# A change to a kernel

A Trainium2 kernel in raw Bass. Each change is traced through the code before it is run; then its result is given, and at the end why.

## The inputs

From the reference program:

~~~python
D_MODEL = 2048
BATCH = 1
SEQ = 256
DEPTH = 1
N_DN_HEADS = 8
DN_HEAD_DIM = 128
DN_WIDTH = N_DN_HEADS * DN_HEAD_DIM
N_FOURIER_GROUPS = 8
FOURIER_GROUP_DIM = 128
FOURIER_WIDTH = N_FOURIER_GROUPS * FOURIER_GROUP_DIM
CONV_WIDTH = 5
CHUNK = 64
D_FF = 4 * D_MODEL
N_BRANCHES = 2
EPS = 1e-6
SPLIT_SIZES = (DN_WIDTH, DN_WIDTH, DN_WIDTH, DN_WIDTH, FOURIER_WIDTH, 4 * N_DN_HEADS, N_BRANCHES * D_MODEL)
IN_WIDTH = int(sum(SPLIT_SIZES))
SPLIT_POINTS = tuple(int(s) for s in np.cumsum(SPLIT_SIZES)[:-1])
N_MEM = 256
BRANCH_W = 1024
N_BRANCH = 3
CHUNK_2 = 128
SG_GROUPS = 8
SG_GROUP_W = BRANCH_W // SG_GROUPS
SSM_GROUP_W = 16
SSM_GROUPS = BRANCH_W // SSM_GROUP_W
SSM_STATE = 64
XA_HEADS = 4
XA_HEAD_DIM = BRANCH_W // XA_HEADS
N_IN = 7 * BRANCH_W + N_BRANCH * D_MODEL
DT_MIN = 1e-3
DT_MAX = 1e-1
EIG_CLIP = 1e-4
_drawn_inputs = setup_inputs
def setup_inputs(seed=0):
    out = dict(first_inputs(seed))
    for name, value in second_inputs(seed + 1).items():
        if name != "x":
            out[name + "_2"] = value
    return out
def setup_inputs(seed=0):
    import zlib
    import numpy as np
    out = dict(_drawn_inputs(seed))
    spreads = {}
    factors = {'g_mix': 3.306,
     'g_dn_head': 6.559,
     'mem_norm_g_2': 8.0,
     'sg_ln_g_2': 30.955,
     'sg_ln_b_2': 200.0,
     'ssm_a_re_2': 64.0,
     'ssm_a_im_2': 24.024,
     'ssm_log_dt_2': 27.656,
     'ssm_b_re_2': 33.912,
     'ssm_b_im_2': 34.272,
     'ssm_c_re_2': 32.52,
     'ssm_c_im_2': 34.688,
     'glu_w_2': 25.193,
     'glu_b_2': 200.0,
     'g_mlp': 8.0,
     'sg_b_2': 5.139,
     'ssm_d_2': 3.3}
    for name, (base, spread) in spreads.items():
        noise = np.random.default_rng([zlib.crc32(name.encode()), seed]).standard_normal(out[name].shape)
        drawn = base * np.exp(spread * noise) if base else spread * noise
        out[name] = __import__('jax').numpy.asarray(drawn.astype(out[name].dtype))
    for name, factor in factors.items():
        out[name] = (out[name] * factor).astype(out[name].dtype)
    return out
~~~

## The kernel

This version passes the check below. Parts that the changes do not touch are left out, as marked.

~~~python
from contextlib import ExitStack
import numpy as np
import concourse.bass as bass
from concourse import mybir
F32 = mybir.dt.float32
F32R = mybir.dt.float32r
ALU = mybir.AluOpType
ACT = mybir.ActivationFunctionType
AX = mybir.AxisListType
P = 128
T = 256
NT = T // P
D = 2048
KD = D // P
W = 1024
KW = W // P
HD = 128
NW = 512
KU = 4
# ... lines 20 to 23 left out
EARLY = 2
EPS = 1e-6
NPIECE = 8
# ... lines 27 to 32 left out
    add = lambda name, n0, n1, units, by: c.extend((name, n, units, by) for n in range(n0, n1))
# ... lines 34 to 61 left out
CHUNKS = weight_chunks()
INDEX = {(c[0], c[1]): i for i, c in enumerate(CHUNKS)}
# ... lines 64 to 68 left out
def emptied(i, by):
    return EMPTIED[2 * i + (by == "dve")]
def end(name, n):
    return FIRST[INDEX[(name, n)] + 1]
# ... lines 73 to 121 left out
def schedule():
    s = {}
    put_at = lambda place, *step: s.setdefault(place, []).append(step)
    put = lambda slot, *step: put_at(2 * slot + 1, *step)
    f = end("w_f", 1)
    for part in range(4):
# ... lines 128 to 142 left out
        at = end("w_v", half)
# ... lines 144 to 151 left out
    at = 2 * end("w_gate_a", 3) - 1
    for part, place in enumerate((0, 2, 4, 6)):
        put_at(at + place, "heads_norm", part)
    for j in range(4):
        put_at(at + 8 + 2 * j, "heads_in", j)
    put(end("w_dn_up", 0), "load_x")
    for n in range(4):
        if n:
            put_at(0 if n == 1 else 2 * n - 3, "x_in", n)
# ... lines 161 to 168 stand in the diff
    put_at(8, "tables")
# ... lines 170 to 184 stand in the diff
            at = 2 * end("w_mlp_up", 2 * p + j) + 1
# ... lines 186 to 198 stand in the diff
    put(end("xa_wv", 1) + 4, "ssm_small", 1)
    for part in range(2, 11):
        put_at(2 * end("xa_wk", 1) - 2 + 2 * part, "ssm_small", part)
# ... lines 202 to 207 left out
        for part, place in enumerate((0, 2, 3, 5)):
# ... lines 209 to 213 left out
    for part in range(3):
# ... lines 215 to 246 left out
        self.count = 0
    def done(self, *names):
        self.count += 1
        for n in names:
            self.new[n] = (self.key, self.count)
        return 1
    def engine_of(self, name):
        return self.old[name][0] if self.old else "act"
    def at(self, *names):
        marks = [self.old[n] if self.old else ("act", 1) for n in names]
        assert len({key for key, _ in marks}) == 1, names
        return max(value for _, value in marks)
# ... lines 259 to 261 left out
KB = 1024
def build(nc, t_in, out, old, new):
    with ExitStack() as ctx:
        sem = lambda n: ctx.enter_context(nc.semaphore(n))
        base = -(-nc.sbuf_base // 64) * 64
        ctx.enter_context(nc.sbuf_tensor("arena", [P, 52984], F32))
        top = [0]
        def at(name, off, shape, dt=F32):
            return nc.alloc_sbuf_tensor_at(name, shape, dt, offset=base + off)
        def take(name, shape, dt=F32):
            n = int(np.prod(shape[1:])) * (2 if dt == mybir.dt.bfloat16 else 4)
            off = top[0]
            top[0] += -(-n // 64) * 64
            return at(name, off, shape, dt)
        raw = take("raw", [P, RAW, UE])
        w_lo = at("w_lo", 0, [P, RAW, UE], F32R)
# ... lines 278 to 283 stand in the diff
            b_hi.append(take(f"b{i}_hi", [P, KW, T], F32R))
            b_lo.append(take(f"b{i}_lo", [P, KW, T], F32R))
        b_raw = [at(f"b{i}_raw", bb + (16 * i + 8) * KB, [P, KW, T]) for i in range(2)]
        small = take("small", [P, NSMALL - 768])
        levels = take("levels", [P, 768], mybir.dt.bfloat16)
        ts = take("ts", [P, 2, NW])
# ... lines 290 to 293 left out
        cols = {}
# ... lines 295 to 334 left out
        x_rows = region("x_rows", 16, [P, NT, D])
        hidden = region("hidden", 0, [P, NT, W])
        mem_rows = region("mem_rows", 8, [P, D])
        m_hi = region("m_hi", 32, [P, KD, T], F32R)
        m_lo = region("m_lo", 48, [P, KD, T], F32R)
        m_raw = region("m_raw", 48, [P, KD, T])
        stage_b = at("stage_b", bb, [P, 4, NW])
        gain = at("gain", bb + 8 * KB, [P, D])
# ... lines 343 to 373 left out
        acc = ctx.enter_context(nc.psum_tensor("acc", [P, 2, NT, NW], F32))
        banks = ctx.enter_context(nc.psum_tensor("banks", [P, 4, NW], F32))
        spilled = nc.dram_tensor("spilled", [len(SPILLS), NT, P, NW], F32).ap()
        act_done, dve_done, pool_done, pe_done = (sem(f"{e}_done") for e in ("act", "dve", "pool", "pe"))
        done = {"act": act_done, "dve": dve_done, "pool": pool_done, "pe": pe_done}
        landed = [sem(f"landed{i}") for i in range(RAW)]
        hi_split, lo_split = sem("hi_split"), sem("lo_split")
        early_hi, early_lo = sem("early_hi"), sem("early_lo")
        quarter_landed = [sem(f"quarter_landed{k}") for k in range(KU)]
        pe_used = sem("pe_used")
        act_emptied, dve_emptied = sem("act_emptied"), sem("dve_emptied")
        spill_stored = [sem(f"spill_stored{i}") for i in range(RAW)]
        out_stored = sem("out_stored")
        loaded = {n: sem(f"loaded_{n}") for n in (
            "x_0", "x_1", "x_2", "x_3", "small", "rest", "w_sc", "level", "dft", "z", "gate0", "gate1", "x2", "mem", "g_final", "c",
            "u", "b_in", "av", "au", "ag", "ln_gb", "w_sg", "km", "vm", "xq", "xg",
            "glu_b", "bg", "post_g")}
# ... lines 391 to 398 left out
        def wide(ap, m):
            return ap.unsqueeze(2).broadcast_to([ap.shape[0], ap.shape[1], m])
# ... lines 401 to 422 left out
        def a_dst(kt, t):
# ... lines 424 to 426 left out
        def wide_jobs(rows, dst, mode, gains=None, ts_=range(NT), kts=KD):
            return [(rows_src(rows, t, kt), dst(kt, t), mode, gains and wide(gains[:, kt:kt + 4], P))
                    for kt in range(0, kts, 4) for t in ts_]
        RMS = {"x": 80, "mlp": 82, "pre": 84, "mem": 86, "final": 88, "out": 90}
        rms = lambda tag, t: st_[:, RMS[tag] + t:RMS[tag] + t + 1]
        pre_gain = st_[:, 124:140]
        A_FREE = {"heads": end("w_gate_a", 3), "mlp": end("w_dn_up", 3), "pre": end("w_mlp_up", 2 * NPIECE - 1)}
        JOBS = {
            "x": wide_jobs(x_rows, a_dst, "gain", cols["g_mix"]),
            "heads": [((lambda t, kt: lambda q: heads[:, t, kt + q, :])(t, kt), a_dst(kt, t), "gain",
                       cols["g_head"].unsqueeze(2).broadcast_to([P, 4, P]))
# ... lines 438 to 444 stand in the diff
                    a_dst(kt, t), "plain", None) for t in range(NT) for kt in (0, 4)],
# ... lines 446 to 451 stand in the diff
                return lambda k: (b_hi[k // KW][:, k % KW, :], b_lo[k // KW][:, k % KW, :])
            if name in ("w_fourier", "w_branch0"):
# ... lines 454 to 456 left out
            if name.startswith("w_mlp_down"):
# ... lines 458 to 461 left out
            first = KW if name == "w_branch1" else 0
# ... lines 463 to 479 left out
        def _(sp):
# ... lines 481 to 499 left out
            def load_gate(k):
                m = "w_gate_f" if k < 4 else "w_gate_a"
                if k < 2:
                    for n in (2, 3):
                        for t in range(NT):
                            sp.wait_ge(spill_stored[(2 * n + t) % RAW], spills_until("w_gate_a", n, t))
                elif k < 6:
                    sp.wait_ge(dve_emptied, emptied(INDEX[("w_fourier", k - 2)], "dve"))
                else:
                    sp.wait_ge(dve_done, me.at(f"w_dn_up{k - 6}.y"))
                load_spilled(gate_in[:, k % 2], m, k % 4, loaded[f"gate{k % 2}"])
            def load_x():
                sp.wait_ge(act_done, me.at("heads.hi"))
                sp.wait_ge(dve_done, me.at("heads.lo"))
                load(x_rows[:, :, :], t_in["x"].rearrange("t p n -> p t n"), loaded["x2"])
            def load_mem(t):
                if t == 0:
                    sp.wait_ge(pe_done, me.at("y.T"))
                else:
                    sp.wait_ge(dve_done, me.at("mem0.T"))
                    sp.wait_ge(dve_done, me.at("mem0.inv"))
                load(mem_rows[:, :], t_in["mem"][t], loaded["mem"])
            def load_g_final():
# ... lines 523 to 533 stand in the diff
                    sp.wait_ge(spill_stored[2 + t], spills_until("xa_wk", 1, t))
                load(b_in[:, :, :, :], t_in["b_in"], loaded["b_in"])
            def load_av():
                sp.wait_ge(pe_done, me.at("ssm16.y"))
                sp.wait_ge(dve_done, me.at("ssm15.DVE"))
                sp.wait_ge(pool_done, me.at("ssm15.POOL"))
# ... lines 540 to 543 left out
            def load_vm():
                sp.wait_ge(pe_done, me.at("km.T"))
                load_rows(vm, "xa_wv", loaded["vm"])
            def load_xq():
                sp.wait_ge(dve_done, me.at("sg.gated"))
                load_rows(xq_rows, "w2_xq", loaded["xq"])
            def load_xg():
                sp.wait_ge(act_done, me.at("xa3.out"))
                sp.wait_ge(pe_done, me.at("xa3.score"))
# ... lines 553 to 571 left out
            def store(i):
                k = SPILL_OF[i]
                for t in range(NT):
                    sp.wait_ge(act_emptied, emptied(i, "act") - NT + t + 1)
                    b = (NT * k + t) % RAW
                    src = stage_b if CHUNKS[i][0].startswith("xa_w") else stage
# ... lines 578 to 617 left out
        def _(act):
# ... lines 619 to 621 left out
            def split(n):
                act.wait_ge(landed[n % RAW], 16 * (n // RAW + (n % RAW > 0)))
                if n >= HIGH:
                    act.wait_ge(pe_used, n - HIGH + 1)
                act.activation(w_hi[:, n % HIGH, :], raw[:, n % RAW, :], ACT.Copy)\
                   .then_inc(hi_split, 1)
            def quarter(n, k):
                c = slice(k * NW, (k + 1) * NW)
                act.wait_ge(landed[n] if n else quarter_landed[k], 16)
                act.activation(w_hi[:, n, c], raw[:, n, c], ACT.Copy).then_inc(early_hi, 1)
            def job(tag, j):
                src, dst, mode, g = JOBS[tag][j]
                if mode == "plain":
                    act.wait_ge(pe_done, me.at(f"{tag}.{j}.T"))
                    act.activation(dst[0], four(bank_of(tag, j)), ACT.Copy)\
                        .then_inc(act_done, me.done(f"{tag}.{j}.hi", f"{tag}.hi"))
                    return
                k = ts_turn[0] % 2
                ts_turn[0] += 1
                act.wait_ge(dve_done, me.at(f"{tag}.{j}.tmp"))
                act.activation(dst[0], four(ts[:, k, :]), ACT.Copy)\
                    .then_inc(act_done, me.done(f"{tag}.{j}.hi", f"{tag}.hi"))
# ... lines 644 to 650 stand in the diff
                    .then_inc(act_done, me.done(f"hidden{p}.{j}.{t}.hi", f"hidden{p}.{j}.hi"))
            def mem_hi(t, n):
# ... lines 653 to 665 stand in the diff
                    quarter(n, 3)
            def heads_in(j):
                act.wait_ge(pe_used, A_FREE["heads"])
                job("heads", j)
# ... lines 670 to 673 left out
            def empty(i):
                name, n, _, by = CHUNKS[i]
                if by != "act":
                    return
                act.wait_ge(pe_used, FIRST[i + 1])
                norm = "x" if i <= INDEX[("w_gate_a", 3)] else "mlp" if name == "w_mlp_up" else \
                    "mem" if name.startswith("xa_w") else "pre"
                if n == 0:
# ... lines 682 to 684 left out
                    elif name == "w2_bx":
                        act.wait_ge(dve_done, me.at("pre.scale"))
                for t in range(NT):
                    src, func = acc[:, i % 2, t, :], ACT.Copy
                    if name == "w_f":
                        dst = f_rows[:, t, n * NW:(n + 1) * NW]
                    elif name in ("w_q", "w_k", "w_v"):
                        dst = qkv[:, ("w_q", "w_k", "w_v").index(name), t, :]
                        if n == 1 and name == "w_q" and t == 0:
                            act.wait_ge(pe_done, me.at("scan0.3.out.PE"))
                            act.wait_ge(dve_done, me.at("scan0.3.out.DVE"))
# ... lines 696 to 702 stand in the diff
                        if k >= RAW:
                            act.wait_ge(spill_stored[k % RAW], 16 * (k // RAW))
                    act.activation(dst, src, func, scale=rms(norm, t)).then_inc(act_emptied, 1)
            def tables():
                act.wait_ge(loaded["rest"], 16)
                act.wait_ge(loaded["w_sc"], 16)
                act.activation(flat(w_sc_hi[:, :, :]), w_sc[:, :], ACT.Copy).then_inc(act_done, me.done("w_sc.hi"))
                act.wait_ge(loaded["level"], 16)
                act.activation(levels[:, :], level_in[:, :], ACT.Copy).then_inc(act_done, me.done("levels"))
            def xo_in(j):
                act.wait_ge(pe_used, end("w2_gate2", 3))
# ... lines 714 to 758 left out
            def conv_silu(half, x):
# ... lines 760 to 762 left out
                dst = (qT, kT, convT)[x]
# ... lines 764 to 774 left out
            def conv_back(half, x):
                for t in range(NT):
                    act.wait_ge(pe_done, me.at(f"v{half}.T{t}"))
                    for c in range(2):
                        rs = slice(64 * c, 64 * c + 64)
                        act.activation(v_mix[rs, (t + c) % 2], four(bank_of(f"v{half}", t)[rs, :]), ACT.Copy)\
                            .then_inc(act_done, me.done(f"v{half}.rows{t}"))
# ... lines 782 to 793 left out
            def solve_y(half, n):
                for t in range(NT):
                    act.wait_ge(pe_done, me.at(f"solve{half}{t}{n}.Y"))
                    act.activation(per_chunk(t)[AXT], bank_of(f"solveY{half}{t}{n}", 0), ACT.Copy)\
                        .then_inc(act_done, me.done(f"solve{half}{t}{n}.Yc"))
            def scan_new(half, st):
                act.wait_ge(pe_done, me.at(f"scan{half}.{st}.new"))
                act.activation(v_new, bank_of(f"scanN{half}{st}", 0), ACT.Copy)\
                    .then_inc(act_done, me.done(f"scan{half}.{st}.vnew"))
# ... lines 803 to 809 stand in the diff
                    act.activation(T_(4), T_(1), ACT.Exp).then_inc(act_done, me.done())
                    act.activation(T_(5), T_(1), ACT.Tanh, scale=0.5).then_inc(act_done, me.done())
# ... lines 812 to 825 left out
            def gelu_turn():
# ... lines 827 to 829 left out
                act.activation(b_hi[1][:, :, :], uT[:, :, :], ACT.Copy).then_inc(act_done, me.done("gelu.hi"))
# ... lines 831 to 853 left out
            def glu_rest():
                act.wait_ge(dve_emptied, emptied(INDEX[("glu_w", 1)], "dve"))
                act.activation(flat(glu[:, :, :]), flat(glu[:, :, :]), ACT.Sigmoid)\
                    .then_inc(act_done, me.done("glu.sig"))
            steps = {"tables": tables, "scalars": scalars, "decays": decays, "fourier": fourier, "conv_in": conv_in, "conv_silu": conv_silu, "conv_root": conv_root,
                     "conv_back": conv_back, "decay": decay, "turn": turn, "solve_y": solve_y,
# ... lines 860 to 867 stand in the diff
                     "pre_root": lambda: root("pre", RMS["pre"], NT),
                     "hidden_square": hidden_square,
                     "ssm_small": ssm_small, "ssm_u": ssm_u, "ssm": ssm,
                     "sg_norm": lambda part: root("sgn", 64, NT) if part == 0 else None,
                     "sg_in": lambda j: job("sg", j), "gelu_turn": gelu_turn,
# ... lines 873 to 889 left out
        def _(pool):
# ... lines 891 to 1006 left out
        def _(dve):
# ... lines 1008 to 1014 left out
            def quarter(n, k):
                c = slice(k * NW, (k + 1) * NW)
                dve.wait_ge(early_hi, KU * n + k + 1)
                dve.tensor_tensor(w_lo[:, n, c], raw[:, n, c], w_hi[:, n, c].bitcast(F32), ALU.subtract)\
                    .then_inc(early_lo, 1)
            def job(tag, j, part=None):
                src, dst, mode, g = JOBS[tag][j]
                if mode == "plain":
                    dve.wait_ge(act_done, me.at(f"{tag}.{j}.hi"))
                    dve.tensor_tensor(dst[1], four(bank_of(tag, j)), dst[0].bitcast(F32), ALU.subtract)\
                        .then_inc(dve_done, me.done(f"{tag}.{j}.lo", f"{tag}.lo"))
                    return
                k = ts_turn[0] % 2
                if part != "lo":
                    ts_turn[0] += 1
                else:
                    k = j % 2
                if mode == "gain" and part != "lo":
                    if ts_user[k]:
                        dve.wait_ge(act_done, me.at(f"{ts_user[k]}.hi"))
                        if part == "tmp":
                            dve.wait_ge(dve_done, me.at(f"{ts_user[k]}.lo"))
                    dve.wait_ge(pe_done, me.at(f"{tag}.{j}.T"))
                    dve.tensor_tensor(four(ts[:, k, :]), four(bank_of(tag, j)), g, ALU.mult)\
                        .then_inc(dve_done, me.done(f"{tag}.{j}.tmp"))
                if part == "tmp":
                    return
                dve.wait_ge(act_done, me.at(f"{tag}.{j}.hi"))
                if mode == "gain":
                    dve.wait_ge(dve_done, me.here())
# ... lines 1045 to 1061 stand in the diff
                dve.tensor_tensor(lo, turned_rows, hi.bitcast(F32), ALU.subtract)\
                    .then_inc(dve_done, me.done(f"hidden{p}.{j}.lo"))
            def heads_in(j):
                dve.wait_ge(pe_used, A_FREE["heads"])
                job("heads", j)
            def stats_in(rows, n, base=0):
                for t, r in enumerate(rows):
                    o = base + 24 * t + 6 * n
                    dve.bn_stats(st_[:, o:o + 6], r[:, n * NW:(n + 1) * NW]).then_inc(dve_done, me.done())
# ... lines 1071 to 1087 left out
                dve.reciprocal(st_[:, out_:out_ + n], st_[:, out_:out_ + n]).then_inc(dve_done, me.done(tag + ".inv"))
            def rows_in(tag, n):
                if tag == "x":
# ... lines 1091 to 1106 stand in the diff
                    job(tag, 2 * n, "lo")
                    job(tag, 2 * n + 1, "lo")
# ... lines 1109 to 1115 stand in the diff
                job("x", 2 * n + 1, "tmp")
# ... lines 1117 to 1148 stand in the diff
                dve.wait_ge(dve_done, me.here())
                for n in (2 * h, 2 * h + 1):
                    o = 24 * t + 6 * n
                    dve.bn_stats(st_[:, o:o + 6], x_rows[:, t, n * NW:(n + 1) * NW]).then_inc(dve_done, me.done())
            def final_root():
                inverse("final", NT, 4, RMS["final"])
            def pre_root():
                inverse("pre", NT, 4, RMS["pre"])
                dve.wait_ge(act_done, me.at("pre.rinv"))
                c, f = RMS["pre"], RMS["final"]
                dve.tensor_tensor(st_[:, c:c + NT], st_[:, c:c + NT], st_[:, f:f + NT], ALU.mult)\
                    .then_inc(dve_done, me.done("pre.scale"))
            def empty(i):
                name, n, _, by = CHUNKS[i]
                if by != "dve":
                    return
                dve.wait_ge(pe_used, FIRST[i + 1])
                if name[:10] == "w_mlp_down" or name == "w_o":
                    dve.wait_ge(dve_emptied, emptied(i, "dve") - NT)
                cs = slice(n * NW, (n + 1) * NW)
                for t in range(NT):
                    src = acc[:, i % 2, t, :]
                    if name in ("w_fourier", "w_dn_up"):
# ... lines 1172 to 1174 left out
                        dst = y_rows[:, t, cs] if k < 4 else gate_in[:, k % 2, t, :]
# ... lines 1176 to 1388 left out
            def heads_norm(part):
                rows = lambda x: x[:, :, :, :].rearrange("p t h c -> p (t h) c")
# ... lines 1391 to 1605 left out
            def sg_norm(part):
                rows = [av[:, t, :] for t in range(NT)]
# ... lines 1608 to 1662 left out
            def xa_gate():
                dve.wait_ge(act_done, me.at("xa3.out"))
                dve.wait_ge(loaded["xg"], 32)
                dve.tensor_tensor(xqT[:, :, :].rearrange("p (h t) c -> p h t c", t=NT), xqT[:, :, :].rearrange("p (h t) c -> p h t c", t=NT),
                    xg_rows[:, :, :].rearrange("p t (h c) -> p h t c", h=4), ALU.mult)\
                    .then_inc(dve_done, me.done("xo.rows"))
            def xo_in(j):
                dve.wait_ge(pe_used, end("w2_gate2", 3))
# ... lines 1671 to 1678 left out
            def glu_gate():
                dve.wait_ge(dve_done, me.here())
                dve.wait_ge(loaded["bg"], 32)
                dve.tensor_tensor(flat(glu[:, :, :]), flat(glu[:, :, :]), flat(bg_rows[:, :, :]), ALU.mult)\
                    .then_inc(dve_done, me.done("glu.rows"))
            def tables():
                dve.wait_ge(loaded["rest"], 16)
                dve.tensor_tensor(pre_gain, cols["g_final"], cols["pre_g"], ALU.mult).then_inc(dve_done, me.done())
                dve.wait_ge(act_done, me.at("w_sc.hi"))
                dve.tensor_tensor(flat(w_sc_lo[:, :, :]), w_sc[:, :], flat(w_sc_hi[:, :, :]).bitcast(F32), ALU.subtract)\
                    .then_inc(dve_done, me.done("w_sc.lo"))
            steps = {"tables": tables, "scalars": scalars, "fourier": fourier, "conv_in": conv_in,
                     "conv_norm": conv_norm, "conv_root": conv_root, "key_rows": key_rows, "decay": decay, "turn": turn, "solve_x": solve_x,
# ... lines 1692 to 1699 stand in the diff
                     "final_root": final_root, "final_scale": final_scale, "pre_root": pre_root,
                     "hidden_turn": hidden_turn, "hidden_lo": hidden_lo,
                     "ssm_small": ssm_small, "ssm": ssm, "sg_norm": sg_norm, "sg_mix": sg_mix,
                     "sg_in": lambda j: job("sg", j), "gelu_turn": gelu_turn, "xa_score": xa_score,
                     "xa_gate": xa_gate, "xo_in": xo_in, "glu_rest": glu_rest, "glu_gate": glu_gate,
                     "glu_in": lambda j: job("glu", j)}
# ... lines 1706 to 1716 left out
            for t in range(NT):
                src = acc[:, last % 2, t, :]
                if t == 0:
                    dve.wait_ge(pe_done, me.at("last.t0"))
                else:
                    dve.wait_ge(pe_used, UNITS)
# ... lines 1723 to 1734 left out
        def _(pe):
# ... lines 1736 to 1747 left out
            def operand_ready(name, u):
# ... lines 1749 to 1758 left out
                if tag:
                    pe.wait_ge(act_done, me.at(f"{tag}.hi"))
                    pe.wait_ge(dve_done, me.at(f"{tag}.lo"))
            def unit(n, part):
                i = CHUNK_AT[n]
                name, col, units, _ = CHUNKS[i]
# ... lines 1765 to 1767 left out
                if u == 0 and part == 0:
                    if i >= 2:
                        by = CHUNKS[i - 2][3]
                        pe.wait_ge(act_emptied if by == "act" else dve_emptied,
                                   emptied(i - 2, by))
                if part == 0 and n >= EARLY:
                    pe.wait_ge(lo_split, n + 1 - EARLY)
                op = operand(name)
                ks = range(part * KU // 2, (part + 1) * KU // 2)
                order = [(k, t) for k in ks for t in range(NT)]
                if n < EARLY:
                    order = [(k, t) for t in range(NT) for k in ks]
                if n == UNITS - 1:
                    order = [(k, part) for k in range(KU)]
# ... lines 1782 to 1789 stand in the diff
                    tk = slice(t * P, (t + 1) * P)
# ... lines 1791 to 1797 stand in the diff
                if part == 1:
                    ins.then_inc(pe_used, 1)
            def job(tag, j):
                src, _, mode, _ = JOBS[tag][j]
                b = take_bank(tag, j, f"{tag}.{j}." + ("lo" if mode == "plain" else "tmp"))
                for q in range(4):
                    ins = pe.transpose(b[:, q * P:(q + 1) * P], src(q), ident)
                ins.then_inc(pe_done, me.done(f"{tag}.{j}.T", f"{tag}.T"))
            def x_in(n):
                pe.wait_ge(loaded[f"x_{n}"], 16)
                job("x", 2 * n)
                job("x", 2 * n + 1)
            def y_in(n):
                pe.wait_ge(dve_done, me.at(f"w_dn_up{n}.y"))
# ... lines 1812 to 1824 stand in the diff
                job("merge", 2 * n + 1)
            def heads_in(j):
                pe.wait_ge(dve_done, me.at("heads.rows"))
                job("heads", j)
# ... lines 1829 to 1831 left out
            def xo_in(j):
                pe.wait_ge(dve_done, me.at("xo.rows"))
                job("xo", j)
            def glu_in(j):
                pe.wait_ge(dve_done, me.at("glu.rows"))
                job("glu", j)
            def scalars(part):
                if part == 0:
                    pe.wait_ge(loaded["rest"], 16)
                    pe.wait_ge(act_done, me.at("w_sc.hi"))
                    pe.wait_ge(dve_done, me.at("w_sc.lo"))
# ... lines 1843 to 2092 left out
                pe.wait_ge(loaded["xq"], 32)
                turned("xq", lambda t, k: xq_rows[:, t, k * P:(k + 1) * P])
            steps = {"scalars": scalars, "decays": decays, "fourier": fourier, "conv_in": conv_in, "conv_norm": conv_norm,
# ... lines 2096 to 2102 stand in the diff
                     "merge_in": merge_in}
            pe.wait_ge(loaded["small"], 16)
            x_in(0)
# ... lines 2106 to 2181 left out
    for _ in range(2):
# ... lines 2183 to 2186 left out
~~~

## The check

Each version is built for the chip and then run in the instruction-level simulator with its race detector on. The run must end, and the outputs must be finite and agree with the reference within bounds. A version can fail by a data race, a semaphore race, a deadlock, NaN or inf, wrong values, a read of memory that it has not written, or a refusal by the build. The simulator fills memory that was never written with NaN and refuses most reads of bytes that still belong to an earlier tile.

## Change 1, to the kernel above

~~~diff
--- before.py
+++ after.py
@@ -161,8 +161,21 @@
         if n >= EARLY:
             put_at(2 * n - 4, "x_scaled", n)
         put_at(2 * end("w_dn_up", n) + 2, "y_in", n)
-        put(end("w_o", n), "mlp_in", n)
-        put_at(2 * end(f"w_mlp_down{NPIECE - 1}", n) + 2, "pre_in", n)
+        at = 2 * end("w_o", n) + 1
+        put_at(at, "mlp_in", n)
+        if n < 3:
+            for part in range(4):
+                put_at(at + 1 + part, "turn_rows", "mlp", n, part, 4)
+            put_at(at + 5, "turn_gain", "mlp", n)
+            put_at(at + 6, "turn_hi", "mlp", n)
+            put_at(at + 7, "turn_lo", "mlp", n)
+        put_at(2 * end(f"w_mlp_down{NPIECE - 1}", n) + 2, "pre_stats", n)
+        at = 2 * end(f"w_mlp_down{NPIECE - 1}", 0) + 3 + 8 * n
+        for part in range(8):
+            put_at(at + part, "turn_rows", "pre", n, part, 2)
+        put_at(at + 9, "turn_gain", "pre", n)
+        put_at(at + 10, "turn_hi", "pre", n)
+        put_at(at + 12, "turn_lo", "pre", n)
         put_at(2 * end("w_branch1", n) + 2, "merge_in", n)
     put_at(7, "x_stats")
     put_at(8, "x_root")
@@ -170,15 +183,16 @@
     f = end("w_dn_up", 3)
     put(f + 1, "load_mem", 0)
     for t in range(NT):
-        e = end("w_mlp_up", 3 + 2 * t)
+        e = end("w_mlp_up", 3 + 4 * t)
         for part in range(16):
             put_at(2 * e + 9 + part, "mem_turn", t, part)
         for n in range(4):
-            put_at(2 * e + 14 + 4 * n, "mem_gain", t, n)
-            put_at(2 * e + 15 + 4 * n, "mem_hi", t, n)
-            put_at(2 * e + 17 + 4 * n, "mem_lo", t, n)
-        put(e + 15, "mem_root", t)
-    put(end("w_mlp_up", 3) + 16, "load_mem", 1)
+            put_at(2 * e + 10 + 4 * n, "mem_stats", t, n)
+            put_at(2 * e + 26 + 4 * n, "mem_gain", t, n)
+            put_at(2 * e + 27 + 4 * n, "mem_hi", t, n)
+            put_at(2 * e + 29 + 4 * n, "mem_lo", t, n)
+        put(e + 12, "mem_root", t)
+    put(end("w_mlp_up", 3) + 20, "load_mem", 1)
     put(end("w_o", 3) + 1, "mlp_root")
     for p in range(NPIECE):
         for j in range(2):
@@ -186,13 +200,13 @@
             for part in range(8):
                 put_at(at + part, "hidden_turn", p, j, part)
             for t in range(NT):
-                put_at(at + 5 + 4 * t, "hidden_square", p, j, t)
-                put_at(at + 7 + 4 * t, "hidden_lo", p, j, t)
+                put_at(at + 9 + t, "hidden_square", p, j, t)
+                put_at(at + 11 + 2 * t, "hidden_lo", p, j, t)
     a = end(f"w_mlp_down{NPIECE - 1}", 3)
     put(a + 1, "final_root")
     for k in range(4):
-        put(a + 2 + k, "final_scale", k)
-    put(a + 6, "pre_root")
+        put(a + 11 + k, "final_scale", k)
+    put(a + 15, "pre_root")
     p = NPIECE - 1
     put(end(f"w_mlp_down{p}", 2) - 2, "load_g_final")
     put(end("xa_wv", 1) + 2, "ssm_small", 0)
@@ -278,6 +292,7 @@
         w_hi = take("w_hi", [P, HIGH, UE], F32R)
         a_hi = take("a_hi", [P, KD, T], F32R)
         a_lo = take("a_lo", [P, KD, T], F32R)
+        a_raw = at("a_raw", top[0] - 16 * KB, [P, KD, T])
         bb = top[0]
         b_hi, b_lo = [], []
         for i in range(2):
@@ -438,7 +453,6 @@
                       for t in range(NT) for kt in (0, 4)],
             "y": wide_jobs(y_rows, b_dst, "plain"),
             "mlp": wide_jobs(x_rows, a_dst, "gain", cols["g_mlp"]),
-            "pre": wide_jobs(x_rows, a_dst, "gain", pre_gain),
             "sg": wide_jobs(av, b_dst, "plain", kts=KW),
             "glu": wide_jobs(glu, lambda kt, t: a_dst(KW + kt, t), "plain", kts=KW),
             "xo": [((lambda t, kt: lambda q: xqT[:, 2 * ((kt + q) // 2) + t, (q % 2) * P:(q % 2 + 1) * P])(t, kt),
@@ -446,6 +460,8 @@
             "merge": wide_jobs(y_rows, b_dst, "plain"),
         }
         mem_piece = lambda t, n: [x[:, 4 * n:4 * n + 4, t * P:(t + 1) * P] for x in (m_raw, m_hi, m_lo)]
+        a_piece = lambda t, n: [x[:, 4 * n:4 * n + 4, t * P:(t + 1) * P] for x in (a_raw, a_hi, a_lo)]
+        TURN_GAIN = {"mlp": cols["g_mlp"], "pre": pre_gain}
         piece = lambda p, j, t: [x[p % 2][:, 4 * j:4 * j + 4, t * P:(t + 1) * P] for x in (b_raw, b_hi, b_lo)]
         def operand(name):
             if name in ("w_o", "w_out"):
@@ -523,11 +539,11 @@
                 sp.wait_ge(pe_used, end(f"w_mlp_down{NPIECE - 2}", 3))
                 load(gain[:, :], t_in["g_final"], loaded["g_final"])
             def load_c():
-                sp.wait_ge(pe_done, me.at("pre.T"))
+                sp.wait_ge(dve_done, me.at("pre.T"))
                 load(c_in[:, 0], t_in["c_re"], loaded["c"])
                 load(c_in[:, 1], t_in["c_im"], loaded["c"])
             def load_u():
-                sp.wait_ge(pe_done, me.at("pre.T"))
+                sp.wait_ge(dve_done, me.at("pre.T"))
                 load_rows(u_rows, "w2_bx", loaded["u"])
             def load_b():
                 for t in range(NT):
@@ -644,7 +660,7 @@
                 ts_user[k] = f"{tag}.{j}"
             def hidden_square(p, j, t):
                 turned_rows, hi, _ = piece(p, j, t)
-                act.wait_ge(dve_done, me.at(f"hidden{p}.{j}.{t}.T"))
+                act.wait_ge(dve_done, me.at(f"hidden{p}.{j}.T"))
                 act.activation(turned_rows, turned_rows, ACT.Square).then_inc(act_done, me.done())
                 act.wait_ge(act_done, me.here())
                 act.activation(hi, turned_rows, ACT.Copy)\
@@ -653,13 +669,21 @@
                 turned_rows, hi, _ = mem_piece(t, n)
                 act.wait_ge(dve_done, me.at(f"mem{t}.{n}.gain"))
                 act.activation(hi, turned_rows, ACT.Copy).then_inc(act_done, me.done(f"mem{t}.{n}.hi", f"mem{t}.hi"))
+            def turn_hi(tag, n):
+                act.wait_ge(pe_used, A_FREE[tag])
+                for t in range(NT):
+                    turned_rows, hi, _ = a_piece(t, n)
+                    act.wait_ge(dve_done, me.at(f"{tag}.{2 * n + t}.gain"))
+                    act.activation(hi, turned_rows, ACT.Copy)\
+                        .then_inc(act_done, me.done(f"{tag}.{2 * n + t}.hi", f"{tag}.hi"))
             def rows_in(tag, n):
                 if tag in A_FREE:
                     act.wait_ge(pe_used, A_FREE[tag])
                 if tag == "x" and n < EARLY:
                     quarter(n, 0)
+                job(tag, 2 * n)
+                if tag == "x" and n < EARLY:
                     quarter(n, 1)
-                job(tag, 2 * n)
                 job(tag, 2 * n + 1)
                 if tag == "x" and n < EARLY:
                     quarter(n, 2)
@@ -696,7 +720,7 @@
                     elif name == "w_mlp_up":
                         dst, func = hidden[:, t, (n % 2) * NW:(n % 2 + 1) * NW], ACT.Relu
                         if n >= 2 and t == 0:
-                            act.wait_ge(dve_done, me.at(f"hidden{n // 2 - 1}.{n % 2}.1.T"))
+                            act.wait_ge(dve_done, me.at(f"hidden{n // 2 - 1}.{n % 2}.T"))
                     else:
                         k, func = NT * SPILL_OF[i] + t, SPILLED[name]
                         dst = (stage_b if name.startswith("xa_w") else stage)[:, k % RAW, :]
@@ -803,7 +827,7 @@
             def ssm_small(part):
                 T_ = lambda i: ssm_t[:, i, :]
                 if part == 0:
-                    act.wait_ge(act_done, me.at("pre.hi"))
+                    act.wait_ge(pe_used, end(f"w_mlp_down{NPIECE - 1}", 3))
                     act.activation(T_(0), cols["log_dt"], ACT.Exp).then_inc(act_done, me.done("ssm.dt"))
                 if part == 1:
                     act.wait_ge(dve_done, me.at("ssm.ab"))
@@ -860,8 +884,8 @@
                      "scan_new": scan_new, "heads_norm": lambda part: root("heads", 64, 16) if part == 1 else None,
                      "heads_in": heads_in,
                      "x_in": lambda n: rows_in("x", n), "y_in": lambda n: rows_in("y", n),
-                     "mlp_in": lambda n: rows_in("mlp", n), "pre_in": lambda n: rows_in("pre", n),
-                     "merge_in": lambda n: rows_in("merge", n), "mem_hi": mem_hi,
+                     "mlp_in": lambda n: rows_in("mlp", n) if n == 3 else None,
+                     "merge_in": lambda n: rows_in("merge", n), "mem_hi": mem_hi, "turn_hi": turn_hi,
                      "x_root": lambda: root("x", RMS["x"], NT), "mlp_root": lambda: root("mlp", RMS["mlp"], NT),
                      "mem_root": lambda t: root(f"mem{t}", RMS["mem"] + t, 1),
                      "final_root": lambda: root("final", RMS["final"], NT),
@@ -1045,17 +1069,57 @@
                 dve.tensor_tensor(dst[1], four(ts[:, k, :]), dst[0].bitcast(F32), ALU.subtract)\
                     .then_inc(dve_done, me.done(f"{tag}.{j}.lo", f"{tag}.lo"))
                 ts_user[k] = f"{tag}.{j}"
+            def turn_strips(rows, raw_rows, first, count, done_as):
+                for o in range(first, first + count):
+                    strip, d = o // 4, o % 4
+                    at, to = slice(32 * strip, 32 * strip + 32), slice(32 * d, 32 * d + 32)
+                    src = rows[at].rearrange("p t (k d i) -> p d t k i", d=4, i=32)[:, d]
+                    dst = raw_rows[to].rearrange("p k (t c) -> p t k c", t=NT)[:, :, :, at]
+                    dve.transpose(dst, src).then_inc(dve_done, me.done(*done_as))
             def hidden_turn(p, j, part):
-                t, strip = part // 4, part % 4
                 if part == 0:
                     dve.wait_ge(act_emptied, emptied(INDEX[("w_mlp_up", 2 * p + j)], "act"))
                     if p == 0 and j == 0:
                         dve.wait_ge(pe_done, me.at("y.T"))
-                at = slice(32 * strip, 32 * strip + 32)
-                rows = hidden[at, t, j * NW:(j + 1) * NW].rearrange("p (g d i) -> p d g i", d=4, i=32)
-                for d in range(4):
-                    out = b_raw[p % 2][32 * d:32 * d + 32, 4 * j:4 * j + 4, t * P + 32 * strip:t * P + 32 * strip + 32]
-                    dve.transpose(out, rows[:, d]).then_inc(dve_done, me.done(f"hidden{p}.{j}.{t}.T"))
+                turn_strips(hidden[:, :, j * NW:(j + 1) * NW], b_raw[p % 2][:, 4 * j:4 * j + 4, :], 2 * part, 2,
+                            (f"hidden{p}.{j}.T",))
+            def turn_rows(tag, n, part, count):
+                if part == 0:
+                    name = "w_o" if tag == "mlp" else f"w_mlp_down{NPIECE - 1}"
+                    dve.wait_ge(dve_emptied, emptied(INDEX[(name, n)], "dve"))
+                    dve.wait_ge(pe_used, A_FREE[tag])
+                turn_strips(x_rows[:, :, n * NW:(n + 1) * NW], a_raw[:, 4 * n:4 * n + 4, :], count * part, count,
+                            (f"{tag}.{n}.T", f"{tag}.T"))
+            def turn_gain(tag, n):
+                dve.wait_ge(dve_done, me.at(f"{tag}.{n}.T"))
+                for t in range(NT):
+                    turned_rows, _, _ = a_piece(t, n)
+                    dve.tensor_tensor(turned_rows, turned_rows, wide(TURN_GAIN[tag][:, 4 * n:4 * n + 4], P), ALU.mult)\
+                        .then_inc(dve_done, me.done(f"{tag}.{2 * n + t}.gain"))
+            def turn_lo(tag, n):
+                for t in range(NT):
+                    turned_rows, hi, lo = a_piece(t, n)
+                    dve.wait_ge(act_done, me.at(f"{tag}.{2 * n + t}.hi"))
+                    dve.tensor_tensor(lo, turned_rows, hi.bitcast(F32), ALU.subtract)\
+                        .then_inc(dve_done, me.done(f"{tag}.{2 * n + t}.lo", f"{tag}.lo"))
+            def mem_turn(t, part):
+                if part == 0:
+                    dve.wait_ge(loaded["mem"], 16 * (t + 1))
+                strip, d = part // 4, part % 4
+                at, to = slice(32 * strip, 32 * strip + 32), slice(32 * d, 32 * d + 32)
+                src = mem_rows[at, :].rearrange("p (k d i) -> p d k i", d=4, i=32)[:, d]
+                dst = m_raw[to, :, t * P + 32 * strip:t * P + 32 * strip + 32]
+                dve.transpose(dst, src).then_inc(dve_done, me.done(f"mem{t}.T"))
+            def mem_gain(t, n):
+                turned_rows, _, _ = mem_piece(t, n)
+                dve.wait_ge(dve_done, me.at(f"mem{t}.T"))
+                dve.tensor_tensor(turned_rows, turned_rows, wide(cols["mem_g"][:, 4 * n:4 * n + 4], P), ALU.mult)\
+                    .then_inc(dve_done, me.done(f"mem{t}.{n}.gain"))
+            def mem_lo(t, n):
+                turned_rows, hi, lo = mem_piece(t, n)
+                dve.wait_ge(act_done, me.at(f"mem{t}.{n}.hi"))
+                dve.tensor_tensor(lo, turned_rows, hi.bitcast(F32), ALU.subtract)\
+                    .then_inc(dve_done, me.done(f"mem{t}.lo"))
             def hidden_lo(p, j, t):
                 turned_rows, hi, lo = piece(p, j, t)
                 dve.wait_ge(act_done, me.at(f"hidden{p}.{j}.{t}.hi"))
@@ -1091,16 +1155,14 @@
                     dve.wait_ge(loaded[f"x_{n}"], 16)
                 elif tag == "mlp":
                     dve.wait_ge(dve_emptied, emptied(INDEX[("w_o", n)], "dve"))
-                elif tag == "pre":
-                    dve.wait_ge(dve_emptied, emptied(INDEX[(f"w_mlp_down{NPIECE - 1}", n)], "dve"))
                 if tag in A_FREE:
                     dve.wait_ge(pe_used, A_FREE[tag])
                 if tag == "x" and n < EARLY:
                     x_scaled(n)
                     quarter(n, 0)
                     job(tag, 2 * n, "lo")
+                    quarter(n, 1)
                     job(tag, 2 * n + 1, "lo")
-                    quarter(n, 1)
                     quarter(n, 2)
                     quarter(n, 3)
                 elif tag == "x":
@@ -1109,7 +1171,7 @@
                 else:
                     job(tag, 2 * n)
                     job(tag, 2 * n + 1)
-                if tag in ("mlp", "pre"):
+                if tag == "mlp":
                     stats_in([x_rows[:, t, :] for t in range(NT)], n)
             def x_scaled(n):
                 job("x", 2 * n, "tmp")
@@ -1117,32 +1179,21 @@
             def x_stats():
                 for n in range(KU):
                     stats_in([x_rows[:, t, :] for t in range(NT)], n)
-            def mem_turn(t, part):
-                n, strip = part // 4, part % 4
-                if part == 0:
-                    dve.wait_ge(loaded["mem"], 16 * (t + 1))
-                at = slice(32 * strip, 32 * strip + 32)
-                rows = mem_rows[at, n * NW:(n + 1) * NW].rearrange("p (g d i) -> p d g i", d=4, i=32)
-                for d in range(4):
-                    out = m_raw[32 * d:32 * d + 32, 4 * n:4 * n + 4, t * P + 32 * strip:t * P + 32 * strip + 32]
-                    dve.transpose(out, rows[:, d]).then_inc(dve_done, me.done(f"mem{t}.{n}.T", f"mem{t}.T"))
-            def mem_gain(t, n):
-                turned_rows, _, _ = mem_piece(t, n)
-                stats_in([mem_rows[:, :]], n, 96)
-                dve.wait_ge(dve_done, me.at(f"mem{t}.{n}.T"))
-                dve.tensor_tensor(turned_rows, turned_rows, wide(cols["mem_g"][:, 4 * n:4 * n + 4], P), ALU.mult)\
-                    .then_inc(dve_done, me.done(f"mem{t}.{n}.gain"))
-            def mem_lo(t, n):
-                turned_rows, hi, lo = mem_piece(t, n)
-                dve.wait_ge(act_done, me.at(f"mem{t}.{n}.hi"))
-                dve.tensor_tensor(lo, turned_rows, hi.bitcast(F32), ALU.subtract)\
-                    .then_inc(dve_done, me.done(f"mem{t}.lo"))
+            def mlp_in(n):
+                if n == 3:
+                    rows_in("mlp", n)
+                else:
+                    dve.wait_ge(dve_emptied, emptied(INDEX[("w_o", n)], "dve"))
+                    stats_in([x_rows[:, t, :] for t in range(NT)], n)
+            def pre_stats(n):
+                dve.wait_ge(dve_emptied, emptied(INDEX[(f"w_mlp_down{NPIECE - 1}", n)], "dve"))
+                stats_in([x_rows[:, t, :] for t in range(NT)], n)
             def final_scale(k):
                 t, h = k // 2, k % 2
                 if k == 0:
                     dve.wait_ge(act_done, me.at("final.rinv"))
                     dve.wait_ge(loaded["g_final"], 16)
-                    dve.wait_ge(pe_done, me.at("pre.T"))
+                    dve.wait_ge(dve_done, me.at("pre.T"))
                 c = slice(h * W, (h + 1) * W)
                 dve.scalar_tensor_tensor(x_rows[:, t, c], x_rows[:, t, c], rms("final", t), gain[:, c], ALU.mult, ALU.mult)\
                     .then_inc(dve_done, me.done())
@@ -1692,8 +1743,11 @@
                      "scan_in": scan_in, "scan_out": scan_out, "heads_norm": heads_norm, "heads_in": heads_in,
                      "x_in": lambda n: rows_in("x", n), "y_in": lambda n: rows_in("y", n), "x_stats": x_stats,
                      "x_scaled": x_scaled,
-                     "mlp_in": lambda n: rows_in("mlp", n), "pre_in": lambda n: rows_in("pre", n),
-                     "merge_in": lambda n: rows_in("merge", n), "mem_turn": mem_turn, "mem_gain": mem_gain, "mem_lo": mem_lo,
+                     "mlp_in": mlp_in, "pre_stats": pre_stats,
+                     "turn_rows": turn_rows, "turn_gain": turn_gain, "turn_lo": turn_lo,
+                     "merge_in": lambda n: rows_in("merge", n),
+                     "mem_turn": mem_turn, "mem_stats": lambda t, n: stats_in([mem_rows[:, :]], n, 96),
+                     "mem_gain": mem_gain, "mem_lo": mem_lo,
                      "x_root": lambda: inverse("x", NT, 4, RMS["x"]),
                      "mlp_root": lambda: inverse("mlp", NT, 4, RMS["mlp"]),
                      "mem_root": lambda t: inverse(f"mem{t}", 1, 4, RMS["mem"] + t, 96),
@@ -1782,8 +1836,7 @@
                 for k, t in order:
                     if n < EARLY:
                         pe.wait_ge(act_done, me.at(f"x.{2 * u + t}.hi"))
-                        pe.wait_ge(dve_done, me.at(f"x.{2 * u + t}.lo"))
-                        pe.wait_ge(early_lo, KU * n + k + 1)
+                        pe.wait_ge(early_hi, KU * n + k + 1)
                     hi, lo = op(KU * u + k)
                     wh = w_hi[:, n % HIGH, k * NW:(k + 1) * NW]
                     wl = w_lo[:, n % RAW, k * NW:(k + 1) * NW]
@@ -1791,7 +1844,11 @@
                     o = acc[:, i % 2, t, :]
                     first, last = u == 0 and k == 0, u == units - 1 and k == KU - 1
                     pe.matmul(o, hi[:, tk], wh, start=first, stop=False)
+                    if n < EARLY:
+                        pe.wait_ge(early_lo, KU * n + k + 1)
                     pe.matmul(o, hi[:, tk], wl, start=False, stop=False)
+                    if n < EARLY:
+                        pe.wait_ge(dve_done, me.at(f"x.{2 * u + t}.lo"))
                     ins = pe.matmul(o, lo[:, tk], wh, start=False, stop=last)
                 if n == UNITS - 1 and part == 0:
                     ins.then_inc(pe_done, me.done("last.t0"))
@@ -1812,13 +1869,11 @@
                 job("y", 2 * n)
                 job("y", 2 * n + 1)
             def mlp_in(n):
+                if n < 3:
+                    return
                 pe.wait_ge(dve_emptied, emptied(INDEX[("w_o", n)], "dve"))
                 job("mlp", 2 * n)
                 job("mlp", 2 * n + 1)
-            def pre_in(n):
-                pe.wait_ge(dve_emptied, emptied(INDEX[(f"w_mlp_down{NPIECE - 1}", n)], "dve"))
-                job("pre", 2 * n)
-                job("pre", 2 * n + 1)
             def merge_in(n):
                 pe.wait_ge(dve_done, me.at(f"w_branch1{n}.y"))
                 job("merge", 2 * n)
@@ -2096,7 +2151,7 @@
                      "conv_back": conv_back, "key_rows": key_rows, "gram": gram, "decay": decay, "turn": turn,
                      "solve_y": solve_y, "solve_x": solve_x, "scan_in": scan_in, "scan_new": scan_new,
                      "scan_out": scan_out,
-                     "heads_in": heads_in, "x_in": x_in, "y_in": y_in, "mlp_in": mlp_in, "pre_in": pre_in,
+                     "heads_in": heads_in, "x_in": x_in, "y_in": y_in, "mlp_in": mlp_in,
                      "ssm_u": ssm_u, "ssm": ssm, "sg_mix": sg_mix,
                      "sg_in": sg_in, "xa_k": xa_k, "xa_q": xa_q, "xa_score": xa_score, "xa_prob": xa_prob,
                      "xa_out": xa_out, "xo_in": xo_in, "glu_rest": glu_rest, "glu_in": glu_in,
~~~

### Trace

1. Hunks in order.
   - Schedule: `mlp_in` split for n<3, `pre_in` replaced by `pre_stats` plus turn steps, memory and hidden steps moved, `final_scale` and `pre_root` moved later.
   - New view `a_raw`; JOBS loses "pre"; `a_piece` and `TURN_GAIN` are added.
   - SP: `load_c` and `load_u` wait on DVE's "pre.T".
   - ACT: `hidden_square` waits for the whole turn, `turn_hi` is new, early quarter 1 moves, and `ssm_small` waits on `pe_used`.
   - DVE: `turn_strips`, `turn_rows`, `turn_gain`, `turn_lo`, a rewritten `mem_turn`, early quarter 1 moved, `mlp_in`, `pre_stats`.
   - PE: early units' waits are split over three matmuls; `pre_in` is removed; `mlp_in` returns for n<3.

2. `a_raw = at("a_raw", top[0] - 16 * KB, [P, KD, T])`. `a_lo` is 16 x 256 x 4 = 16384 bytes and was taken immediately before, so the view covers `a_lo` exactly and grows nothing. Does `turn_lo` destroy its input? It computes `lo = turned_rows - hi` at identical addresses and access patterns, element by element. `m_raw`/`m_lo` have the same alias.

3. Geometry of `turn_strips`. For `o = 0`, strip 0, d 0: the source is partitions 0-31, shape [32, 2, 4, 32], from columns 128k + i. The destination is partitions 0-31, `a_raw[i, k, 128t + c]`, c 0-31. For o = 7, strip 1, d 3: source partitions 32-63, columns 128k + 96 + i, destination partitions 96-127, c 32-63. For o = 15: source 96-127, destination 96-127, c 96-127. That gives feature 128k + 32d + i on partition 32d + i, the layout PE's transpose gave. The calls cover 8 parts x 2 or 4 parts x 4, all 16 blocks. Each is a VectorE 32x32-block transpose with three free dims and one input; the Trainium skill describes VectorE transposes as 32x32 blocks in SBUF, which this keeps.

4. "mlp" for n<3. Who releases `a`? `turn_rows` part 0 has `dve.wait_ge(pe_used, A_FREE[tag])`, the end of `w_dn_up` 3, and waits for `dve_emptied` of `w_o` n, so `x_rows` is written. `turn_gain` waits for `f"{tag}.{n}.T"`; `turn_hi` waits for each `.gain`; `turn_lo` waits for each `.hi`, which transitively covers the gain's write. Places: parts at+1 to at+4, gain at+5, hi at+6, lo at+7. n = 3 goes through PE jobs 6 and 7, and all three engines skip the earlier jobs. ACT and DVE `ts_turn` both lose six counts, so slot parity stays equal.

5. Names. The turn marks "mlp.0.T" to "mlp.2.T" on DVE and jobs mark "mlp.6.T", "mlp.7.T" on PE; they do not collide. "mlp.T" changes key, but no printed reader asks for it. The `.hi`/`.lo` names for 0-7 are all marked once, by ACT and DVE, the engines PE's `operand_ready` waits on.

6. "pre" places. Let a be end of the last `w_mlp_down` column; two units per column put end 0 at a-6. Turn of n starts at 2(a-6)+3+8n. n = 0 begins at 2a-9, after `pre_stats` 0 at 2a-10. n = 3 runs 2a+15 to 2a+22, gain 2a+24, hi 2a+25, lo 2a+27. `final_scale` 0 is at 2(a+11)+1 = 2a+23, just after the last strip, and waits `dve_done, me.at("pre.T")`. So `x_rows` is overwritten only after the strips read it.

7. Deadlock question: does PE need `pre.7.lo` before DVE's place 2a+27, while DVE earlier waits on PE? The chunk order is left out. `load_b` waiting on `xa_wk` spills, and the memory operand's turn finishing in the MLP, indicate xa chunks between the MLP and the w2 chunks: two columns of four units each for `xa_wv` and `xa_wk`, 16 units. PE then first needs `pre` at 2a+32, after 2a+27. `pre_root` at 2a+31 also falls before it. Under that order no cycle forms.

8. `ssm_small` 0, at `end("xa_wv", 1) + 2`, about place 2a+21. The old ACT wait on `pre.hi` would now name ACT's own later increment at 2a+25, hence the new `pe_used` wait for the end of `w_mlp_down`. Does it lose cover? Old `pre.hi` implied PE past the last down column and DVE past its emptying; the new wait keeps the PE part. The memory of `ssm_t` is left out. The old wait did not cover `final_scale`, so overlap with `gain` was not protected by it either.

9. `load_c` and `load_u` wait on `pre.T` with DVE's semaphore, matching its new producer. That last strip waited for `dve_emptied` of the last column, hence for PE, so the cover remains. The risk is SP blocking weight loads until 2a+22 if either load is issued early; the issue places are left out.

10. Memory path. `mem_turn` part 0 waits for `loaded["mem"]`; stats follow at 2e+10 to 2e+22, root at 2e+25, gain from 2e+26, lo to 2e+41. `load_mem(1)` waits for "mem0.T" and "mem0.inv", so both strips and stats have finished reading. Its place is 2e+41; the second turn begins four up-columns plus downs after the first. `mem_turn` uses all 16 k per instruction, shape [32, 16, 32], all 16 parts covering strips and d. `mem_gain` waits for the last "mem0.T".

11. Hidden. Every turn part now marks "hidden{p}.{j}.T"; squares at at+9 and at+10 wait for it, after parts at+0 to at+7. `empty` of `w_mlp_up` n>=2 waits on the same new name, so both t rows are read before being overwritten. lo at at+11 and at+13 follows ACT's hi. Printed readers of the old per-t name are all changed.

12. Early units. ACT order: quarter 0, job 2n, quarter 1, job 2n+1, quarters 2, 3. DVE: both tmps, quarter 0, lo, quarter 1, lo, 2, 3. Both advance without crossing. PE for n = 0, k = 0 waits `early_hi` 1 before wh, `early_lo` 1 before wl, x lo before `lo`; n = 1, k = 3 waits 8. Each operand's writer is waited on before its first read.

13. Same-engine stats: `pre_stats` 3 at 2a+2 precedes `final_root` at 2a+3; `final_scale` rewrites the stats only at 2a+23 onward, and `pre_root` follows its last at 2a+29.

14. Forecast: no certain fault appears. The riskiest new access is `final_scale` rewriting `x_rows`, closed by its wait on DVE's last "pre.T". The remaining doubt is a hang around the late `pre.T`, with the SP places out of view. A pass is expected.

Verdict before the run: it passes the check (chance of passing: 73 in 100).

### Result

The version passed the check. It also gave the right result on a Trainium2 chip.

## Why change 1 passed

A near version failed with a data race:

~~~text
RaceCondition: Single-core race (core 0)
READ(x_rows_96) without proper synchronization with prior op WRITE(x_rows_96) which is DVE instruction #475, but this READ is only synchronized with DVE instructions through #472.
Prior Instruction I-4724 : DVE TensorTensor wait:S[loaded_x2]>=16 out=[dt.float32@x_rows_96_set:[[4096, 128], [1, 512]]] in=[dt.float32@x_rows_96_set:[[4096, 128], [1, 512]], dt.float32@acc_set:[[2048, 128], [1, 512]]] op=AluOpType.add  update:S[dve_emptied]++1
Current Instruction I-4728 : DVE BNStats out=[dt.float32@stats_65_set:[[144, 128], [1, 6]]] in=[dt.float32@x_rows_96_set:[[4096, 128], [1, 512]]]  update:S[dve_done]++1
~~~

From that version to this one:

~~~diff
--- before.py
+++ after.py
@@ -828,5 +828,5 @@
                 T_ = lambda i: ssm_t[:, i, :]
                 if part == 0:
-                    act.wait_ge(act_done, me.at("pre.hi"))
+                    act.wait_ge(pe_used, end(f"w_mlp_down{NPIECE - 1}", 3))
                     act.activation(T_(0), cols["log_dt"], ACT.Exp).then_inc(act_done, me.done("ssm.dt"))
                 if part == 1:
@@ -1184,6 +1184,8 @@
                     rows_in("mlp", n)
                 else:
+                    dve.wait_ge(dve_emptied, emptied(INDEX[("w_o", n)], "dve"))
                     stats_in([x_rows[:, t, :] for t in range(NT)], n)
             def pre_stats(n):
+                dve.wait_ge(dve_emptied, emptied(INDEX[(f"w_mlp_down{NPIECE - 1}", n)], "dve"))
                 stats_in([x_rows[:, t, :] for t in range(NT)], n)
             def final_scale(k):
~~~

The easiest break is DVE reading back its own output. For `w_o` and the last `w_mlp_down`, `empty` writes `x_rows` by an add that increments `dve_emptied`; soon after, `stats_in` runs `dve.bn_stats` on those rows. Before the change, `rows_in` held this wait for "mlp" and "pre", ahead of the jobs and of `stats_in`. The change moves the statistics into `mlp_in` (n < 3) and `pre_stats`, and each begins with its own `dve.wait_ge(dve_emptied, emptied(INDEX[...], "dve"))`. The same wait in `turn_rows` could not serve: it comes at place at+1, after `mlp_in` at at.

The near version lacks exactly those two waits. Its message names DVE add I-4724 (#475, `update:S[dve_emptied]++1`) and DVE BNStats I-4728, synchronized only through #472. The wait on `loaded_x2` makes this likely `mlp_in(0)`; the "pre" counterpart is not run.

The rule is in the Trainium skill's VectorE page: a DRAIN does not make a same-engine read-after-write safe. The message enforces it.

The other differing line, in `ssm_small`, matters too: `me.at("pre.hi")` would make ACT wait at about 2a+21 for its own increment at 2a+25. That hang is likely, not run.

The trace in hindsight. The forecast was right, but the trace never quoted the deciding waits. Step 4 cited only the `dve_emptied` wait in `turn_rows`, one place after the statistics. Step 13, "pre_stats 3 at 2a+2 precedes final_root at 2a+3", closed same-engine traffic by place alone; its numbers recount, but order does not make a read-after-write safe.

Step 5, ""mlp.T" changes key", is likely false: `done` overwrites, and the PE block, printed after DVE's, marks it last through job 7, so the key stays PE's. No printed line reads it.

Step 7 guessed the chunk order, and steps 8 and 9 rested on left-out memory and load places. The pass settles the doubts of a hang and of unordered reuse for the simulator; the chip run gave a right result.

To carry over. When statistics are moved out of a routine that waited for the same engine's writes, check that each new routine waits on the writer's semaphore before its first read; a wait in a later step or program order on VectorE does not cover it.
